# A change to a kernel

A Trainium2 kernel in raw Bass. Each change is traced through the code before it is run; then its result is given, and at the end why.

## The inputs

From the reference program:

~~~python
D_MODEL = 1024
BATCH = 1
SEQ = 512
DEPTH = 2
N_EVEN = (DEPTH + 1) // 2
N_ODD = DEPTH // 2
NSA_HEADS = 8
HEAD_DIM = 64
KV_GROUPS = 2
HEADS_PER_GROUP = NSA_HEADS // KV_GROUPS
N_BRANCH = 3
CMP_BLOCK = 32
CMP_STRIDE = 16
CMP_HIDDEN = 128
SEL_BLOCK = 64
SEL_TOPK = 8
WINDOW = 512
Q_BLOCK = 128
FORCE_BONUS = 1e4
NEG = -1e30
POOL_WIDTH = D_MODEL // 2
POOL_WINDOWS = (2, 4, 8, 16)
POOL_GROUPS = len(POOL_WINDOWS)
POOL_GROUP_DIM = POOL_WIDTH // POOL_GROUPS
NSA_WIDTH = NSA_HEADS * HEAD_DIM
KV_WIDTH = KV_GROUPS * HEAD_DIM
GATE_WIDTH = NSA_HEADS * N_BRANCH
IN_WIDTH = NSA_WIDTH + N_BRANCH * 2 * KV_WIDTH + GATE_WIDTH + POOL_WIDTH
MIX_WIDTH = NSA_WIDTH + POOL_WIDTH
CONV_WIDTH = 31
FFN_HIDDEN = -(-8 * D_MODEL // (3 * 256)) * 256
DEPTH_2 = 1
GLA_HEADS = 4
GLA_DK = 64
GLA_DV = 128
GLA_QK_DIM = GLA_HEADS * GLA_DK
GLA_V_DIM = GLA_HEADS * GLA_DV
GATE_RANK = 16
GATE_NORMALIZER = 16.0
CHUNK = 64
CONV_DIM = 512
CONV_WIDTH_2 = 3
IN_DIM = sum(IN_SPLITS)
def setup_inputs(seed=0):
    out = dict(first_inputs(seed))
    for name, value in second_inputs(seed + 1).items():
        if name != "x":
            out[name + "_2"] = value
    return out
def setup_inputs(seed=0):
    import zlib
    import numpy as np
    out = dict(_drawn_inputs(seed))
    spreads = {}
    factors = {'cmp_pos_k': 8.0,
     'conv_b_pw1': 3.768,
     'conv_ln_b': 4.489,
     'conv_b_pw2': 2.701,
     'b_gate_2': 3.8,
     'gn_g_2': 3.755,
     'ln3_g_2': 27.76}
    for name, (base, spread) in spreads.items():
        noise = np.random.default_rng([zlib.crc32(name.encode()), seed]).standard_normal(out[name].shape)
        drawn = base * np.exp(spread * noise) if base else spread * noise
        out[name] = __import__('jax').numpy.asarray(drawn.astype(out[name].dtype))
    for name, factor in factors.items():
        out[name] = (out[name] * factor).astype(out[name].dtype)
    return out
~~~

## The kernel

This version passes the check below. Parts that the changes do not touch are left out, as marked.

~~~python
from contextlib import ExitStack
import concourse.bass as bass
from concourse import mybir
F32 = mybir.dt.float32
F32R = mybir.dt.float32r
ALU = mybir.AluOpType
ACT = mybir.ActivationFunctionType
AXX = mybir.AxisListType.X
P = 128
S = 512
TB = S // P
D = 1024
KD = D // P
SLOT = 2048
NH, GR, HPG, DH = 8, 2, 4, 64
NCMP = 31
NCP = 32
FH = 2816
KF = FH // P
KHALF = KF // 2
IN1 = 1816
CONV = 31
CPAD = CONV - 1
PPAD = 16
CH = 64
NCH = S // CH
GH, GDK, GDV = 4, 64, 128
LEVELS = (32, 16, 8, 4, 2, 1)
PHASES = [
# ... lines 30 to 35 left out
N0, T0, F0 = {}, {}, {}
_n = _t = _f = 0
for _name, _c, _per in PHASES:
    N0[_name], T0[_name], F0[_name] = _n, _t, _f
    _n, _t = _n + _c, _t + int(_c * _per)
    _f += _c if _per == 2 else 0
NPANEL, NTILE = _n, _t
PARAMS = [("mix_norm", 16), ("ffn_norm", 16), ("final_norm", 8), ("ln1_g_2", 8), ("ln2_g_2", 8), ("ln3_g_2", 8),
          ("lnf_g_2", 8), ("pool_scale", 4), ("conv_b_pw1", 16), ("conv_b_dw", 8), ("conv_ln_g", 8),
          ("conv_ln_b", 8), ("conv_b_pw2", 8), ("b_gate_2", 2), ("gn_g_2", 1)]
COL = {}
# ... lines 47 to 54 left out
NORMS = [COL["mix_norm"], COL["ffn_norm"], COL["mix_norm"] + 8, COL["ffn_norm"] + 8, COL["final_norm"],
# ... lines 56 to 58 left out
OFF = {3: 0, 2: 512, 0: 896, 1: 1024}
class Chain:
    def __init__(self, eng, sem):
        self.eng, self.sem, self.base, self.j = eng, sem, 0, 0
    def link(self, ins):
        ins.then_inc(self.sem, 1)
        self.j += 1
        self.eng.wait_ge(self.sem, self.base + self.j)
    def loop(self, i, per):
        self.before = self.base + self.j
        self.base, self.j, self.per = i * per + self.before, 0, per
    def done(self, count):
        assert self.j == self.per, self.j
        self.base, self.j = self.before + count * self.per, 0
def program(nc, t):
    ctx = ExitStack()
    with ctx:
        def sb(name, shape, dt=F32):
            return ctx.enter_context(nc.sbuf_tensor(name, shape, dt))
        sems = {}
        def sem(name):
            if name not in sems:
                sems[name] = ctx.enter_context(nc.semaphore(name))
            return sems[name]
# ... lines 83 to 88 left out
        rstd = sb("rstd", [P, S])
# ... lines 90 to 100 left out
        def region(parts):
            got = []
            with ExitStack() as r:
                for name, shape, dt in parts:
                    got.append(r.enter_context(nc.sbuf_tensor(name, shape, dt)))
            return got
        xt, prow = region([("xt", [P, TB, D], F32), ("prow", [P, 4, P], F32)])
        (q_sb, k_sb, vf, v_tm, cmp_hi, cmp_lo, g_tm, kbd, vbd, ghid, w2c, cvalid, pinv, up,
         wsum, dist, slopes, slope_st, biast, q_st, s_sb, pt, acc, mx, nmx, sm, rec, rg, otmp, cmx, csm,
         ) = region([
             ("q_sb", [P, HPG, S], F32), ("k_sb", [P, 2, S], F32), ("vf", [P, 2, S], F32),
             ("v_tm", [P, 2, TB, P], F32), ("cmp_hi", [P, 16, 62], F32R), ("cmp_lo", [P, 16, 62], F32R),
             ("g_tm", [P, TB, 24], F32), ("kbd", [P, 2 * NCP], F32), ("vbd", [P, GR, HPG * DH], F32),
             ("ghid", [P, 2, 62], F32), ("w2c", [P, 2, DH], F32), ("cvalid", [P, TB, NCP], F32), ("pinv", [P, PPAD], F32), ("up", [P, 4, PPAD + S], F32),
             ("wsum", [P, 2, PPAD + S], F32), ("dist", [P, S], F32), ("slopes", [P, NH], F32), ("slope_st", [P, GR], F32),
             ("biast", [P, 2, S], F32), ("q_st", [P, S], F32), ("s_sb", [P, 2, 1280], F32),
             ("pt", [P, 1280], F32), ("acc", [P, TB, NH * DH], F32), ("mx", [P, 2, TB], F32),
             ("nmx", [P, 2, TB], F32), ("sm", [P, 2, TB], F32), ("rec", [P, TB], F32), ("rg", [P, TB], F32),
             ("otmp", [P, TB, DH], F32), ("cmx", [P, 32], F32), ("csm", [P, 32], F32),
         ])
        pc_t = vf
        gsig = t2[0:24, 0]
        cbias = s_sb[:, 1, 0:TB * 256].rearrange("p (b c) -> p b c", b=TB)
        c2 = acc[:, 0:2, :]
        cmpf = acc[:, 2:4, :].rearrange("p b c -> p (b c)")[:, 0:16 * 62].rearrange("p (k n) -> p k n", k=16)
        kvc = pt[:, 0:2 * S].rearrange("p (j t) -> p j t", j=2)
        hid_hi, hid_lo = region([("hid_hi", [P, KF, S], F32R), ("hid_lo", [P, KF, S], F32R)])
        z, zc, mean, zsum = region([("z", [P, 2, CPAD + S], F32), ("zc", [P, KD, S], F32), ("mean", [P, S], F32),
                                 ("zsum", [P, S], F32)])
        (q2, k2, v2f, v2, gs, cbt, ccx, glr, wgu, la, la2, scan1, bc, qkd, glm, kdt, qe) = region([
            ("q2", [P, 2, S], F32), ("k2", [P, 2, S], F32), ("v2f", [P, GH, S], F32),
            ("v2", [P, TB, GH * GDV], F32), ("gs", [P, GH, S], F32), ("cbt", [P, 4, S], F32),
# ... lines 133 to 142 left out
        ps = [ctx.enter_context(nc.psum_tensor(f"ps{i}", [P, S], F32)) for i in range(8)]
        raw_full = [sem("raw_full0"), sem("raw_full1")]
        hi_done, split_done = sem("hi_done"), sem("split_done")
        panel_done, tile_done, bank_free = sem("panel_done"), sem("tile_done"), sem("bank_free")
        def bank(tile):
            return ps[tile % 4]
        block = ctx.enter_context(nc.Block())
        @block.sync
        def _(sp):
            def load(n, slot, halves):
                if not (isinstance(n, int) and n < 2):
                    sp.wait_ge(split_done, n - 1)
                for dst, src in halves:
                    sp.dma_start(dst, src).then_inc(raw_full[slot], 16)
            def slot8(s):
                return raw[:, s].rearrange("p (k j c) -> p k j c", k=KD, j=2)
            def cols256(w, c0, s):
                v = w.rearrange("(k p) n -> p k n", p=P)
                r = raw[:, s].rearrange("p (k c) -> p k c", k=KD)
                return [(r[:, 0:4, :], v[:, 0:4, c0]), (r[:, 4:8, :], v[:, 4:8, c0])]
            def pair(w, c0, c1, s):
                v = w.rearrange("(k p) n -> p k n", p=P)
                r = slot8(s)
                return [(r[:, :, 0, :], v[:, :, c0]), (r[:, :, 1, :], v[:, :, c1])]
            def straight(name, count, halves):
                for i in range(count):
                    n = N0[name] + i
                    load(n, n % 2, halves(i, n % 2))
            def looped(name, count, halves):
                with sp.Fori(0, count // 2) as i:
                    for j in range(2):
                        n = N0[name] + j
                        load(2 * i + n, n % 2, halves(2 * i + j, n % 2))
# ... lines 176 to 196 left out
            looped("mix", 4, lambda i, s: cols256(t["mix_w_out"][0], bass.ds(i * 256, 256), s))
            def ffn(up, dn, wg, wu, wd, off):
                looped(up, KF, lambda i, s: pair2(wg, bass.ds(i * 128, 128), wu, bass.ds(off + i * 128, 128), s))
                wdv = wd.rearrange("(h k p) n -> p h k n", p=P, h=2)
                r = [raw[:, s, 0:KHALF * P].rearrange("p (k c) -> p k c", k=KHALF) for s in range(2)]
                n = N0[dn]
                with sp.Fori(0, KD) as m:
                    for h in range(2):
                        s = (n + h) % 2
                        load(2 * m + n + h, s, [
                            (r[s][:, 0:6, :], wdv[:, h, 0:6, bass.ds(m * P, P)]),
                            (r[s][:, 6:KHALF, :], wdv[:, h, 6:KHALF, bass.ds(m * P, P)])])
            def pair2(wa, c0, wb, c1, s):
                r = slot8(s)
                return [(r[:, :, 0, :], wa.rearrange("(k p) n -> p k n", p=P)[:, :, c0]),
                        (r[:, :, 1, :], wb.rearrange("(k p) n -> p k n", p=P)[:, :, c1])]
# ... lines 213 to 228 left out
            def ple(i, s):
                r = raw[:, s, 0:1280].rearrange("p (k c) -> p k c", c=P)
                return [(r[:, 0:8], t["w_ple_gate_2"][0].rearrange("(k p) n -> p k n", p=P)[:, :, bass.ds(i * P, P)]),
                        (r[:, 8:10], t["w_ple_proj_2"][0].rearrange("(k p) n -> p k n", p=P)[:, :, bass.ds(i * P, P)])]
# ... lines 233 to 238 left out
        def _(pool):
# ... lines 240 to 254 left out
            pool.wait_ge(sem("setup_copied"), 1 + KD)
            pool.memset(up[:, :, 0:PPAD], 0.0).then_inc(sem("att_zero"), 1)
            pool.memset(kbd[:, :], 0.0).then_inc(sem("att_zero"), 1)
            pool.memset(vbd[:, :, :], 0.0).then_inc(sem("att_zero"), 1)
            for dst, src in ((w2c[:, 0], t["cmp_k_w2"][0]), (w2c[:, 1], t["cmp_v_w2"][0]), (cbias[:, :, :], t["cbias"]),
                             (cvalid[:, :, :], t["cvalid"]), (dist[:, :], t["dist"]), (slopes[:, :], t["slopes"]),
                             (pinv[:, :], t["pinv"])):
                pool.dma_start(dst, src).then_inc(sem("att_consts"), 16)
            pool.wait_ge(sem("att_consts"), 16 * 7)
            pool.wait_ge(sem("att_zero"), 1)
            own = Chain(pool, sem("pool_seq"))
            def stage(u, r, g, first):
                if not first:
                    pool.wait_ge(sem("s_ready"), u - 1)
                    pool.wait_ge(sem("nmax_ready"), u - 1)
                h = slice(g * DH, (g + 1) * DH)
                own.link(pool.tensor_copy(slope_st[:, g:g + 1], slopes[:, bass.ds(r + g * HPG, 1)]))
                own.link(pool.tensor_copy(q_st[h, :], q_sb[h, bass.ds(r, 1), :]))
                pool.tensor_tensor(biast[:, g, :], dist[:, :], slope_st[:, g:g + 1].broadcast_to([P, S]), ALU.mult)\
                    .then_inc(sem("staged"), 1)
            def stage_rest(b):
                with pool.Fori(0, HPG - 1) as r:
                    own.loop(r, 2 * GR)
                    for g in range(GR):
                        stage(2 * r + (8 * b + g + 2), r + 1, g, False)
                    own.done(HPG - 1)
            pool.wait_ge(bank_free, T0["q"] + 8)
            for g in range(GR):
                stage(g, 0, g, True)
            for gi in range(4):
                pool.wait_ge(bank_free, T0["u"] + gi + 5)
                src, lo, w = up[:, gi], 0, 2 << gi
                for lev in range(gi + 1):
                    step = 1 << lev
                    lo += step
                    dst = wsum[:, lev % 2]
                    own.link(pool.tensor_tensor(dst[:, lo:], src[:, lo:], src[:, lo - step:PPAD + S - step], ALU.add))
                    src = dst
                pool.tensor_scalar(src[:, PPAD + w:], src[:, PPAD + w:], 1.0 / w, None, ALU.mult)
                own.link(pool.tensor_tensor(src[:, PPAD:PPAD + w], src[:, PPAD:PPAD + w], pinv[:, 0:w], ALU.mult))
                pool.tensor_tensor(up[:, gi, PPAD:], src[:, PPAD:], up[:, gi, PPAD:], ALU.subtract)\
                    .then_inc(sem("d_ready"), 1)
                pool.wait_ge(sem("d_ready"), gi + 1)
            stage_rest(0)
            for g in range(GR):
                stage(8 + g, 0, g, False)
            stage_rest(1)
            pool.wait_ge(bank_free, T0["qk2"] + 4)
            pool.dma_start(wgu[:, :], t["w_gate_up_2"][0]).then_inc(sem("gla_consts"), 16)
            pool.dma_start(glm[:, :, :], t["glm"]).then_inc(sem("gla_consts"), 16)
            pool.memset(scan1[:, :], 1.0).then_inc(sem("gla_set"), 1)
            pool.memset(ccx[:, :, 0:2], 0.0).then_inc(sem("gla_set"), 1)
# ... lines 307 to 312 left out
        def _(act):
            seq = Chain(act, sem("act_seq"))
            def hi(n, i=0):
                act.wait_ge(raw_full[n % 2], 32 * i + 32 * (n // 2 + 2))
                if n >= 2:
                    act.wait_ge(panel_done, 2 * i + (n - 1))
                act.activation(whi[:, n % 2], raw[:, n % 2], ACT.Copy).then_inc(hi_done, 1)
            def square(q, k, src, kk=None):
                if q or k >= 2:
                    act.wait_ge(sem("sq_added"), k + (8 * q - 1))
                act.activation(sq[:, (k if kk is None else kk) % 2], src, ACT.Square).then_inc(sem("sq_ready"), 1)
            def cast(dst, src, name, scale=1.0):
                act.activation(dst, src, ACT.Copy, scale=scale).then_inc(sem(name), 1)
            def gain(q, k):
                return par[:, bass.ds(NORMS[q] + k, 1)]
            def root(q):
                act.wait_ge(sem("sumsq"), q + 1)
                act.activation(rstd[:, :], ps[4][:, :], ACT.Sqrt, bias=(eps5 if q == LN else eps6)[:, :],
                               scale=1.0 / D).then_inc(sem("std_ready"), 1)
# ... lines 332 to 336 left out
            act.wait_ge(sem("setup_copied"), KD + 1)
            for k in range(KD):
                cast(act_hi[:, k], x[:, k], f"xhi{MIX}", gain(MIX, k))
                if k >= 2:
                    square(MIX, k, x[:, k])
            root(MIX)
            for name, count, _ in PHASES[:4]:
                for i in range(count):
                    hi(N0[name] + i + 1)
            hi(N0["gate"] + 1)
            act.wait_ge(bank_free, T0["gate"] + 5)
            act.activation(gsig, t1[0:24, 0], ACT.Sigmoid).then_inc(sem("gate_sig"), 1)
            for i in range(2):
                hi(N0["u"] + i + 1)
            for j, name in enumerate(("ck", "cv")):
                act.wait_ge(sem("cmp_set"), j + 1)
                if j:
                    act.wait_ge(panel_done, N0["cv"])
                cast(cmp_hi[:, :, :], cmpf[:, :, :], "cmp_hi")
                hi(N0[name] + 1)
                act.wait_ge(bank_free, T0[name] + 5)
                act.activation(ghid[:, j], t1[:, j, 0:62], ACT.Gelu_apprx_tanh).then_inc(sem("ghid_ready"), 1)
            act.wait_ge(sem("c_shifted"), 1)
            act.activation(s_sb[:, 0, 0:1024], s_sb[:, 0, 0:1024], ACT.Exp).then_inc(sem("c_exp"), 1)
            act.wait_ge(sem("c_pv"), 2)
            act.activation(acc[:, 1], ps[1][:, :], ACT.Copy)
            act.wait_ge(sem("c_pv"), 4)
            act.activation(acc[:, 3], ps[3][:, :], ACT.Copy).then_inc(sem("pt_a"), 1)
            def exps(u, g):
                act.wait_ge(sem("nmax_ready"), u + 1)
                for qb in range(TB):
                    w = (qb + 1) * P
                    e = s_sb[:, g, OFF[qb]:OFF[qb] + w]
                    ins = act.activation(e, e, ACT.Exp, bias=nmx[:, g, qb:qb + 1], accum_out=sm[:, g, qb:qb + 1])
                ins.then_inc(sem("p_ready"), 1)
            def copy_pt(u, g):
                act.wait_ge(sem("pt_ready"), 3 * u + 1)
                act.wait_ge(sem("pv_ready"), u + 1)
                act.activation(pt[:, 0:512], ps[6][:, :], ACT.Copy).then_inc(sem("pt_a"), 1)
                act.wait_ge(sem("pt_ready"), 3 * u + 2)
                act.activation(pt[:, 1024:1280], ps[3 * g + 2][:, 256:512], ACT.Copy).then_inc(sem("pt_a"), 1)
            for b in range(2):
                for g in range(GR):
                    exps(8 * b + g, g)
                with act.Fori(0, HPG - 1) as r:
                    for g in range(GR):
                        copy_pt(2 * r + (8 * b + g), g)
                        exps(2 * r + (8 * b + g + 2), g)
                for g in range(GR):
                    copy_pt(8 * b + 6 + g, g)
            for gi in range(4):
                act.wait_ge(sem("d_ready"), gi + 1)
                cast(act_hi[:, 4 + gi], up[:, gi, PPAD:], "d_hi")
            hi(N0["pool"] + 1)
            for k in range(4):
                act.wait_ge(sem("oT_ready"), k + 1)
                cast(act_hi[:, k], ps[4 + k][:, :], "o_hi")
            for gi in range(4):
                act.wait_ge(bank_free, T0["pool"] + gi + 5)
                cast(act_hi[:, 4 + gi], t1[:, gi % 2], "y_hi")
            def late(q, name, extra=None):
                for i in range(4):
                    hi(N0[name] + i + 1)
                    for k in (2 * i, 2 * i + 1):
                        act.wait_ge(bank_free, T0[name] + k + 5)
                        square(q, k, x[:, k])
                act.wait_ge(panel_done, N0[name] + 4)
                for k in range(KD):
                    cast(act_hi[:, k], x[:, k], f"xhi{q}", gain(q, k))
# ... lines 406 to 481 left out
            for h in range(GH):
                act.wait_ge(sem("go_sum"), h + 1)
                act.wait_ge(sem("go_rstd"), h) if h else None
                act.activation(t3[:, h % 2], ps[h][:, :], ACT.Sqrt, bias=eps6[:, :], scale=1.0 / GDV)\
                    .then_inc(sem("go_std"), 1)
# ... lines 487 to 497 left out
            def ple(i, j, more):
                if more:
                    hi(N0["ple"] + j + 1, i)
                act.wait_ge(bank_free, 4 * i + (T0["ple"] + 2 * j + 5))
                act.activation(t3[:, j], t1[:, j], ACT.Sigmoid).then_inc(sem("ple_sig"), 1)
                act.wait_ge(sem("ple_x"), 2 * i + (j + 1))
                square(OUT, 2 * i + j, x[:, bass.ds(2 * i + j, 1), :], j)
# ... lines 505 to 511 left out
        def _(pe):
            def mm3(out, lhs, rhs, start, stop):
                pe.matmul(out, lhs[0], rhs[0], start=start, stop=False)
                pe.matmul(out, lhs[0], rhs[1], start=False, stop=False)
                return pe.matmul(out, lhs[1], rhs[0], start=False, stop=stop)
            def slot(n, k, width=256, c0=0):
                a = slice(k * width + c0, k * width + c0 + P)
                return whi[:, n % 2, a], wlo[:, n % 2, a]
            def act_k(k):
                return act_hi[:, k], act_lo[:, k]
            def tile(T, i4, lhs, rhs, ks, sig, start=True, stop=True, act_wait=None):
                if start:
                    pe.wait_ge(bank_free, i4 + (T + 1))
                for k in ks:
                    if act_wait:
                        pe.wait_ge(sem(act_wait), k + 1)
                    ins = mm3(bank(T)[:, :], lhs(k), rhs(k), start and k == ks[0], stop and k == ks[-1])
                ins.then_inc(sig, 1)
            def panel2(name, j, i=0, lhs=None, act_wait=None, after=None):
                n, T = N0[name] + j, T0[name] + 2 * j
                pe.wait_ge(split_done, 2 * i + (n + 1))
                for c in range(2):
                    f = lhs(n, c) if lhs else (lambda k: slot(n, k, 256, c * P))
                    tile(T + c, 4 * i, f, act_k, range(KD), panel_done if c else tile_done,
                         act_wait=act_wait if c == 0 else None)
                    if c == 0 and after:
                        after()
            def sumsq(q):
                pe.wait_ge(sem("sq_added"), 8 * q + 8)
                pe.matmul(ps[4][:, :], ones[:, :], sqacc[:, :], start=True, stop=True).then_inc(sem("sumsq"), 1)
            pe.wait_ge(sem("ident_in"), 16)
            pe.wait_ge(sem("x_in"), 16 * TB)
# ... lines 544 to 555 left out
            for i in range(2):
                panel2("q", i, act_wait=f"act{MIX}" if i == 0 else None,
                       after=(lambda: sumsq(MIX)) if i == 0 else None)
            panel2("kvc", 0)
# ... lines 560 to 574 left out
            for j, name in enumerate(("ck", "cv")):
                n, T = N0[name], T0[name]
                pe.wait_ge(split_done, n + 1)
                pe.wait_ge(sem("cmp_lo"), j + 1)
                pe.wait_ge(bank_free, T + 1)
                for k in range(16):
# ... lines 581 to 586 left out
                        .then_inc(sem("kcmp_ready"), 1)
                else:
                    for g in range(GR):
                        ins = pe.matmul(ps[5][0:NCMP, g * DH:(g + 1) * DH], ghid[:, 1, g * NCMP:(g + 1) * NCMP],
                                        w2c[:, 1], start=True, stop=True)
                    ins.then_inc(sem("vcmp_ready"), 1)
            pe.wait_ge(sem("kbd_ready"), 1)
            pe.wait_ge(sem("vbd_ready"), 1)
            pe.wait_ge(bank_free, T0["pool"] + 4)
            for b in range(TB):
                for r in range(HPG):
                    out = ps[b // 2][:, (b % 2) * 256:(b % 2 + 1) * 256].rearrange("p (g r n) -> p g r n", g=GR, r=HPG)
                    ins = pe.matmul(out[:, :, r, :], q_sb[:, r, b * P:(b + 1) * P], kbd[:, :],
                                    start=True, stop=True)
            ins.then_inc(sem("c_scores"), 1)
            pe.wait_ge(sem("c_probs"), 1)
            for g in range(GR):
                for b in range(TB):
                    ins = pe.transpose(ps[6 + g][:, b * P:(b + 1) * P],
                                       s_sb[:, 0, b * 256 + g * P:b * 256 + (g + 1) * P], ident[:, :])
            ins.then_inc(sem("c_pT"), 1)
            pe.wait_ge(sem("c_pT_copied"), 1)
            for b in range(TB):
                for g in range(GR):
                    ins = pe.matmul(ps[b][:, g * 256:(g + 1) * 256], pc_t[:, g, b * P:(b + 1) * P], vbd[:, g],
                                    start=True, stop=True)
                ins.then_inc(sem("c_pv"), 1)
            def scores(u, b, g, first=False):
                pe.wait_ge(sem("staged"), u + 1)
                h = slice(g * DH, (g + 1) * DH)
                for qb, bk, c in ((3, 0, 0), (2, 1, 0), (0, 1, 384), (1, 2, 0)):
                    if qb == 1 and not first:
                        pe.wait_ge(sem("pt_a"), 2 * u - 1)
                    ins = pe.matmul(ps[3 * g + bk][:, c:c + (qb + 1) * P], q_st[h, qb * P:(qb + 1) * P],
                                    k_sb[h, b, 0:(qb + 1) * P], start=True, stop=True)
                ins.then_inc(sem("s_ready"), 1)
            def output(u, b, g, then=None):
                def pT(kb, bk, c):
                    for qb in range(kb, TB):
                        o = OFF[qb] + kb * P
                        ins = pe.transpose(ps[bk][:, c + (qb - kb) * P:c + (qb - kb + 1) * P],
                                           s_sb[:, g, o:o + P], ident[:, :])
                    return ins
                pe.wait_ge(sem("p_ready"), u + 1)
                pe.wait_ge(sem("pt_a"), 2 * u + 1)
                pT(0, 6, 0).then_inc(sem("pt_ready"), 1)
                pT(2, 3 * g + 2, 256).then_inc(sem("pt_ready"), 1)
                pe.wait_ge(sem("pv_out"), u + 1)
                pT(1, 7, 0)
                pT(3, 7, 384).then_inc(sem("pt_ready"), 1)
                if then:
                    then()
                pe.wait_ge(sem("pt_v"), u + 1)
                pe.wait_ge(sem("pt_a"), 2 * u + 3)
                start_of = {0: 0, 1: 512, 3: 896, 2: 1024}
                for qb in range(TB):
                    for kb in range(qb + 1):
                        o = start_of[kb] + (qb - kb) * P
                        ins = pe.matmul(ps[7][:, qb * DH:(qb + 1) * DH], pt[:, o:o + P],
                                        v_tm[:, b, kb, g * DH:(g + 1) * DH], start=kb == 0, stop=kb == qb)
                ins.then_inc(sem("pv_ready"), 1)
            pe.wait_ge(sem("c_done"), 1)
            pe.wait_ge(sem("pt_a"), 1)
            for b in range(2):
                for g in range(GR):
                    scores(8 * b + g, b, g, True)
                with pe.Fori(0, HPG - 1) as r:
                    for g in range(GR):
                        output(2 * r + (8 * b + g), b, g, lambda: scores(2 * r + (8 * b + g + 2), b, g))
                for g in range(GR):
                    output(8 * b + 6 + g, b, g)
            n = N0["pool"]
            pe.wait_ge(split_done, n + 1)
            for gi in range(4):
                pe.wait_ge(sem("d_lo"), gi + 1)
                pe.wait_ge(bank_free, T0["pool"] + gi + 1)
                ins = mm3(bank(T0["pool"] + gi)[:, :], slot(n, gi, P), act_k(4 + gi), True, True)
            ins.then_inc(panel_done, 1)
# ... lines 665 to 674 left out
            def ffn(f, q, up_, dn):
                panel2(up_, 0, act_wait=f"act{q}", after=lambda: sumsq(q))
                panel2(up_, 1)
                with pe.Fori(1, KF // 2) as i:
# ... lines 679 to 690 left out
            ffn(0, FFN1, "up1", "dn1")
            panel2("pw1", 0, act_wait=f"act{CONVIN}", after=lambda: sumsq(CONVIN))
            panel2("pw1", 1)
            with pe.Fori(1, 4) as i:
                for j in range(2):
                    panel2("pw1", j, i)
            pe.wait_ge(sem("zsum_ready"), 1)
            pe.matmul(ps[5][:, :], ones[:, :], zsum[:, :], start=True, stop=True).then_inc(sem("zmean_ready"), 1)
            sumsq(LN)
            panel2("pw2", 0, act_wait="zlo")
# ... lines 701 to 705 left out
            sumsq(FINAL)
            panel2("qk2", 0, act_wait=f"act{GLAIN}", after=lambda: sumsq(GLAIN))
            panel2("qk2", 1)
            for name in ("v2", "g2"):
# ... lines 710 to 730 left out
            def head(h):
                return slice((h % 2) * GDK, (h % 2 + 1) * GDK), h // 2, (h % 2) * 2 + h // 2
# ... lines 733 to 781 left out
            for h in range(GH):
                pe.wait_ge(sem("osq_ready"), h + 1)
                pe.matmul(ps[h][:, :], ones[:, :], osq, start=True, stop=True).then_inc(sem("go_sum"), 1)
            pe.wait_ge(sem("go_lo"), GH)
            pe.wait_ge(sem("yc_lo"), 4)
# ... lines 787 to 790 left out
            def ple(i, j, **kw):
                n, T = N0["ple"] + j, T0["ple"] + 2 * j
                pe.wait_ge(split_done, 2 * i + (n + 1))
                tile(T, 4 * i, lambda k: slot(n, k, P), act_k, range(KD), tile_done, act_wait=kw.get("act_wait"))
                if kw.get("act_wait"):
                    sumsq(PLE)
# ... lines 797 to 822 left out
        def _(ve):
            seq = Chain(ve, sem("dve_seq"))
            def lo(n, i=0):
                ve.wait_ge(hi_done, 2 * i + (n + 1))
                ve.tensor_tensor(wlo[:, n % 2], raw[:, n % 2], whi[:, n % 2].bitcast(F32), ALU.subtract)\
                    .then_inc(split_done, 1)
            def first(name, j, i=0):
                ve.wait_ge(tile_done, 2 * i + (F0[name] + j + 1))
                return bank(T0[name] + 2 * j)
            def second(name, j, i=0):
                ve.wait_ge(panel_done, 2 * i + (N0[name] + j + 1))
                return bank(T0[name] + 2 * j + 1)
            def scaled(dst, src, parts=slice(0, P)):
                ve.tensor_tensor(dst, src[parts, :], rstd[parts, :], ALU.mult).then_inc(bank_free, 1)
            def add_square(q, k, kk=None):
                ve.wait_ge(sem("sq_ready"), k + (8 * q + 1))
                if q or k:
                    ve.wait_ge(sem("sq_added"), k + 8 * q)
                ve.tensor_tensor(sqacc[:, :], sqacc[:, :], sq[:, (k if kk is None else kk) % 2], ALU.add)\
                    .then_inc(sem("sq_added"), 1)
            def gain(q, k):
                return par[:, bass.ds(NORMS[q] + k, 1)]
            def low(dst, src, high, wait, count, sig, scale=None):
                ve.wait_ge(sem(wait), count)
                if scale is None:
                    ve.tensor_tensor(dst, src, high.bitcast(F32), ALU.subtract).then_inc(sem(sig), 1)
                else:
                    ve.scalar_tensor_tensor(out=dst, in0=src, scalar=scale, in1=high.bitcast(F32), op0=ALU.mult,
                                            op1=ALU.subtract).then_inc(sem(sig), 1)
            def low_norm(q, k):
                low(act_lo[:, k], x[:, k], act_hi[:, k], f"xhi{q}", k + 1, f"act{q}", gain(q, k))
            def inv(q):
                ve.wait_ge(sem("std_ready"), q + 1)
                ve.memset(sqacc[:, :], 0.0)
                seq.link(ve.reciprocal(rstd[:, :], rstd[:, :]))
# ... lines 858 to 873 left out
            for i in range(2):
                lo(N0["q"] + i + 1)
                if i == 0:
                    inv(MIX)
                for c in range(2):
                    src = (second if c else first)("q", i)
                    ve.scalar_tensor_tensor(out=q_sb[:, 2 * i + c], in0=src[:, :], scalar=DH ** -0.5, in1=rstd[:, :],
                                            op0=ALU.mult, op1=ALU.mult).then_inc(bank_free, 1)
            lo(N0["kvc"] + 1)
            for j in range(2):
                src = (second if j else first)("kvc", 0)
                scaled(kvc[:, j], src)
            ve.wait_ge(bank_free, T0["kvc"] + 6)
            def spread(j):
                for g in range(GR):
                    for odd in range(2):
                        ins = ve.tensor_copy(c2[odd * DH:(odd + 1) * DH, g, 0:S - odd],
                                             kvc[g * DH:(g + 1) * DH, j, odd:S])
                seq.link(ins)
            def blocks(j):
                pos = par[:, COL["cmp_pos_v" if j else "cmp_pos_k"]:][:, 0:16]
                for g in range(GR):
                    for h in range(2):
                        src = c2[:, g, 16 * h:16 * h + 16 * NCMP].rearrange("p (n l b) -> p l n b", l=8, b=2)[:, :, :, 0]
                        ins = ve.tensor_tensor(cmpf[:, 8 * h:8 * h + 8, g * NCMP:(g + 1) * NCMP], src,
                                               pos[:, 8 * h:8 * h + 8].unsqueeze(2).broadcast_to([P, 8, NCMP]),
                                               ALU.add)
                ins.then_inc(sem("cmp_set"), 1)
            spread(0)
            blocks(0)
            for br, name in enumerate(("kvs", "kvw")):
                lo(N0[name] + 1)
                scaled(k_sb[:, br], first(name, 0))
                src = second(name, 0)
                scaled(vf[:, br], src)
                ve.wait_ge(sem("vT_ready"), br + 1)
                ve.tensor_copy(v_tm[:, br, :, :].rearrange("p k c -> p (k c)"), ps[5 + br][:, :])\
                    .then_inc(sem("v_copied"), 1)
            lo(N0["gate"] + 1)
            ve.wait_ge(panel_done, N0["gate"] + 1)
            scaled(t1[0:24, 0], bank(T0["gate"]), slice(0, 24))
            lo(N0["u"] + 1)
            ve.wait_ge(sem("att_zero"), 3)
            for c in range(2):
                scaled(up[:, c, PPAD:], (second if c else first)("u", 0))
            ve.wait_ge(sem("gT_ready"), 1)
            seq.link(ve.tensor_copy(g_tm[:, :, :].rearrange("p b c -> p (b c)"), ps[7][:, 0:TB * 24]))
            lo(N0["u"] + 2)
            for c in range(2):
                scaled(up[:, 2 + c, PPAD:], (second if c else first)("u", 1))
# ... lines 924 to 931 left out
                ve.tensor_copy(t1[:, j, 0:62], bank(T0[name])[:, 0:62]).then_inc(bank_free, 1)
            ve.wait_ge(sem("kcmp_ready"), 1)
            for g in range(GR):
                ins = ve.tensor_copy(kbd[g * DH:(g + 1) * DH, g * NCP:g * NCP + NCMP],
                                     ps[4][0:DH, g * NCMP:(g + 1) * NCMP])
            ins.then_inc(sem("kbd_ready"), 1)
            ve.wait_ge(sem("vcmp_ready"), 1)
            for g in range(GR):
                for r in range(HPG):
                    ins = ve.tensor_copy(vbd[r * NCP:r * NCP + NCMP, g, r * DH:(r + 1) * DH],
                                         ps[5][0:NCMP, g * DH:(g + 1) * DH])
            ins.then_inc(sem("vbd_ready"), 1)
            ve.wait_ge(sem("att_consts"), 16 * 7)
# ... lines 945 to 951 left out
            def over(v):
                return v.unsqueeze(2).broadcast_to([P, 32, NCP])
            seq.link(ve.tensor_reduce(cmx[:, :], c3, AXX, ALU.max))
            ve.tensor_tensor(c3, c3, over(cmx[:, :]), ALU.subtract).then_inc(sem("c_shifted"), 1)
            ve.wait_ge(sem("c_exp"), 1)
            seq.link(ve.tensor_reduce(csm[:, :], c3, AXX, ALU.add))
# ... lines 958 to 976 left out
            ve.wait_ge(sem("pt_a"), 1)
            def softmax(u, g):
                ve.wait_ge(sem("s_ready"), u + 1)
                ve.wait_ge(sem("staged"), u + 1)
                ve.memset(nmx[:, g, :], 0.0)
                for qb, bk, c in ((3, 0, 0), (2, 1, 0), (0, 1, 384), (1, 2, 0)):
                    w = (qb + 1) * P
                    ins = ve.tensor_tensor_reduce(s_sb[:, g, OFF[qb]:OFF[qb] + w], ps[3 * g + bk][:, c:c + w],
                                                  biast[:, g, S - w:S], 1.0, -3e38, ALU.add, ALU.max,
                                                  mx[:, g, qb:qb + 1])
                seq.link(ins)
                ve.tensor_scalar(nmx[:, g, :], mx[:, g, :], -1.0, None, ALU.mult).then_inc(sem("nmax_ready"), 1)
            def output(u, r, b, g):
                ve.wait_ge(sem("p_ready"), u + 1)
                seq.link(ve.reciprocal(rec[:, :], sm[:, g, :]))
                seq.link(ve.tensor_tensor(rg[:, :].unsqueeze(2), rec[:, :].unsqueeze(2),
                                          g_tm[:, :, bass.ds(3 * r + (12 * g + 1 + b), 1)], ALU.mult))
                ve.wait_ge(sem("pt_ready"), 3 * u + 3)
                ve.tensor_copy(pt[:, 512:1024], ps[7][:, :]).then_inc(sem("pt_v"), 1)
                ve.wait_ge(sem("pv_ready"), u + 2)
                seq.link(ve.tensor_tensor(otmp[:, :, :], ps[7][:, 0:TB * DH].rearrange("p (b d) -> p b d", b=TB),
                                          rg[:, :].unsqueeze(2).broadcast_to([P, TB, DH]), ALU.mult))
                o = acc[:, :, bass.ds(DH * r + g * HPG * DH, DH)]
                ve.tensor_tensor(o, o, otmp[:, :, :], ALU.add).then_inc(sem("pv_out"), 1)
                ve.wait_ge(sem("pv_out"), u + 2)
            for b in range(2):
                for g in range(GR):
                    softmax(8 * b + g, g)
                with ve.Fori(0, HPG - 1) as r:
                    seq.loop(r, 8)
                    for g in range(GR):
                        output(2 * r + (8 * b + g), r, b, g)
                        softmax(2 * r + (8 * b + g + 2), g)
                    seq.done(HPG - 1)
                for g in range(GR):
                    output(8 * b + 6 + g, HPG - 1, b, g)
            for gi in range(4):
                low(act_lo[:, 4 + gi], up[:, gi, PPAD:], act_hi[:, 4 + gi], "d_hi", gi + 1, "d_lo")
            lo(N0["pool"] + 1)
# ... lines 1016 to 1018 left out
            for gi in range(4):
                if gi >= 2:
                    ve.wait_ge(sem("y_hi"), gi - 1)
                ve.tensor_scalar(t1[:, gi % 2], bank(T0["pool"] + gi)[:, :],
                                 par[:, COL["pool_scale"] + gi:COL["pool_scale"] + gi + 1], None, ALU.mult)\
                    .then_inc(bank_free, 1)
                low(act_lo[:, 4 + gi], t1[:, gi % 2], act_hi[:, 4 + gi], "y_hi", gi + 1, "y_lo")
            def late(q, name, bias=None):
                for i in range(4):
                    lo(N0[name] + i + 1)
# ... lines 1029 to 1112 left out
            for k in range(KD + 1):
                if k < KD:
                    if k >= 2:
                        ve.wait_ge(sem("zhi"), k - 1)
                    ve.wait_ge(sem("ln_centered"), k + 1)
                    ve.tensor_tensor(t1[:, k % 2], zc[:, k], rstd[:, :], ALU.mult).then_inc(sem("ln_scaled"), 1)
                if k:
                    low(act_lo[:, k - 1], t3[:, (k - 1) % 2], act_hi[:, k - 1], "zhi", k, "zlo")
# ... lines 1121 to 1131 left out
            for i, dst in enumerate((q2, k2)):
# ... lines 1133 to 1135 left out
                for c in range(2):
                    src = (second if c else first)("qk2", i)
                    ve.scalar_tensor_tensor(out=dst[:, c], in0=src[:, :], scalar=1.0 if i else GDK ** -0.5,
                                            in1=rstd[:, :], op0=ALU.mult, op1=ALU.mult).then_inc(bank_free, 1)
            for name, dst in (("v2", v2f), ("g2", gs)):
                for i in range(2):
# ... lines 1142 to 1235 left out
            for h in range(GH):
                ve.wait_ge(sem("go_std"), h + 1)
                ve.reciprocal(rstd[:, :], t3[:, h % 2]).then_inc(sem("go_rstd"), 1)
                ve.wait_ge(sem("go_rstd"), h + 1)
                seq.link(ve.tensor_tensor(t2[:, h % 2], ps[4 + h][:, :], rstd[:, :], ALU.mult))
# ... lines 1241 to 1252 left out
            def ple(i, j, more):
                if more:
                    lo(N0["ple"] + j + 1, i)
                scaled(t1[:, j], first("ple", j, i))
                src = second("ple", j, i)
                ve.wait_ge(sem("ple_sig"), 2 * i + (j + 1))
                ve.tensor_tensor(t2[:, j], src[:, :], t3[:, j], ALU.mult).then_inc(bank_free, 1)
                ve.wait_ge(bank_free, 4 * i + (T0["ple"] + 2 * j + 6))
                xk = x[:, bass.ds(2 * i + j, 1), :]
                ve.tensor_tensor(xk, xk, t2[:, j], ALU.add).then_inc(sem("ple_x"), 1)
                add_square(OUT, 2 * i + j, j)
# ... lines 1264 to 1276 left out
_CONSTS = ["ident", "dist", "slopes", "cbias", "cvalid", "pinv", "glm"]
_INS = ["x", "mix_norm", "ffn_norm", "nsa_w_in", "cmp_pos_k", "cmp_pos_v", "cmp_k_w1", "cmp_k_w2", "cmp_v_w1",
# ... lines 1279 to 1307 left out
def kernel(**inputs):
# ... lines 1309 to 1314 left out
    for name in _INS + _CONSTS:
        a = _np.ascontiguousarray(consts[name] if name in consts else inputs[name])
        arrays[f"in_{name}_dram"] = a
        tensors[name] = nc.dram_tensor(f"in_{name}_dram", a.shape, mybir.dt.from_np(a.dtype), kind="ExternalInput").ap()
    tensors["out"] = nc.dram_tensor("out_0_dram", (1, S, D), F32, kind="ExternalOutput").ap()
# ... lines 1320 to 1323 left out
~~~

## The check

Each version is built for the chip and then run in the instruction-level simulator with its race detector on. The run must end, and the outputs must be finite and agree with the reference within bounds. A version can fail by a data race, a semaphore race, a deadlock, NaN or inf, wrong values, a read of memory that it has not written, or a refusal by the build. The simulator fills memory that was never written with NaN and refuses most reads of bytes that still belong to an earlier tile.

## Change 1, to the kernel above

~~~diff
--- before.py
+++ after.py
@@ -105,15 +105,17 @@
                     got.append(r.enter_context(nc.sbuf_tensor(name, shape, dt)))
             return got
         xt, prow = region([("xt", [P, TB, D], F32), ("prow", [P, 4, P], F32)])
-        (q_sb, k_sb, vf, v_tm, cmp_hi, cmp_lo, g_tm, kbd, vbd, ghid, w2c, cvalid, pinv, up,
-         wsum, dist, slopes, slope_st, biast, q_st, s_sb, pt, acc, mx, nmx, sm, rec, rg, otmp, cmx, csm,
+        (q_hi, q_lo, k_hi, k_lo, vf, v_tm, cmp_hi, cmp_lo, g_tm, kbd, kbd_hi, kbd_lo, vbd, ghid, w2c, cvalid, pinv, up,
+         wsum, dist, slopes, slope_st, biast, s_sb, pt, acc, mx, nmx, sm, rec, rg, otmp, cmx, csm,
          ) = region([
-             ("q_sb", [P, HPG, S], F32), ("k_sb", [P, 2, S], F32), ("vf", [P, 2, S], F32),
+             ("q_hi", [P, HPG, S], F32R), ("q_lo", [P, HPG, S], F32R), ("k_hi", [P, 2, S], F32R),
+             ("k_lo", [P, 2, S], F32R), ("vf", [P, 2, S], F32),
              ("v_tm", [P, 2, TB, P], F32), ("cmp_hi", [P, 16, 62], F32R), ("cmp_lo", [P, 16, 62], F32R),
-             ("g_tm", [P, TB, 24], F32), ("kbd", [P, 2 * NCP], F32), ("vbd", [P, GR, HPG * DH], F32),
+             ("g_tm", [P, TB, 24], F32), ("kbd", [P, 2 * NCP], F32), ("kbd_hi", [P, 2 * NCP], F32R),
+             ("kbd_lo", [P, 2 * NCP], F32R), ("vbd", [P, GR, HPG * DH], F32),
              ("ghid", [P, 2, 62], F32), ("w2c", [P, 2, DH], F32), ("cvalid", [P, TB, NCP], F32), ("pinv", [P, PPAD], F32), ("up", [P, 4, PPAD + S], F32),
              ("wsum", [P, 2, PPAD + S], F32), ("dist", [P, S], F32), ("slopes", [P, NH], F32), ("slope_st", [P, GR], F32),
-             ("biast", [P, 2, S], F32), ("q_st", [P, S], F32), ("s_sb", [P, 2, 1280], F32),
+             ("biast", [P, 2, S], F32), ("s_sb", [P, 2, 1280], F32),
              ("pt", [P, 1280], F32), ("acc", [P, TB, NH * DH], F32), ("mx", [P, 2, TB], F32),
              ("nmx", [P, 2, TB], F32), ("sm", [P, 2, TB], F32), ("rec", [P, TB], F32), ("rg", [P, TB], F32),
              ("otmp", [P, TB, DH], F32), ("cmx", [P, 32], F32), ("csm", [P, 32], F32),
@@ -123,6 +125,7 @@
         cbias = s_sb[:, 1, 0:TB * 256].rearrange("p (b c) -> p b c", b=TB)
         c2 = acc[:, 0:2, :]
         cmpf = acc[:, 2:4, :].rearrange("p b c -> p (b c)")[:, 0:16 * 62].rearrange("p (k n) -> p k n", k=16)
+        q_f, k_f = up[:, :, PPAD:], wsum[:, :, PPAD:]
         kvc = pt[:, 0:2 * S].rearrange("p (j t) -> p j t", j=2)
         hid_hi, hid_lo = region([("hid_hi", [P, KF, S], F32R), ("hid_lo", [P, KF, S], F32R)])
         z, zc, mean, zsum = region([("z", [P, 2, CPAD + S], F32), ("zc", [P, KD, S], F32), ("mean", [P, S], F32),
@@ -265,24 +268,22 @@
             own = Chain(pool, sem("pool_seq"))
             def stage(u, r, g, first):
                 if not first:
-                    pool.wait_ge(sem("s_ready"), u - 1)
                     pool.wait_ge(sem("nmax_ready"), u - 1)
-                h = slice(g * DH, (g + 1) * DH)
                 own.link(pool.tensor_copy(slope_st[:, g:g + 1], slopes[:, bass.ds(r + g * HPG, 1)]))
-                own.link(pool.tensor_copy(q_st[h, :], q_sb[h, bass.ds(r, 1), :]))
                 pool.tensor_tensor(biast[:, g, :], dist[:, :], slope_st[:, g:g + 1].broadcast_to([P, S]), ALU.mult)\
                     .then_inc(sem("staged"), 1)
             def stage_rest(b):
                 with pool.Fori(0, HPG - 1) as r:
-                    own.loop(r, 2 * GR)
+                    own.loop(r, GR)
                     for g in range(GR):
                         stage(2 * r + (8 * b + g + 2), r + 1, g, False)
                     own.done(HPG - 1)
-            pool.wait_ge(bank_free, T0["q"] + 8)
             for g in range(GR):
                 stage(g, 0, g, True)
             for gi in range(4):
                 pool.wait_ge(bank_free, T0["u"] + gi + 5)
+                if gi == 0:
+                    pool.wait_ge(sem("k_lo"), 2)
                 src, lo, w = up[:, gi], 0, 2 << gi
                 for lev in range(gi + 1):
                     step = 1 << lev
@@ -340,9 +341,16 @@
                 if k >= 2:
                     square(MIX, k, x[:, k])
             root(MIX)
-            for name, count, _ in PHASES[:4]:
-                for i in range(count):
-                    hi(N0[name] + i + 1)
+            for i in range(2):
+                hi(N0["q"] + i + 1)
+                for k in (2 * i, 2 * i + 1):
+                    act.wait_ge(bank_free, T0["q"] + k + 5)
+                    cast(q_hi[:, k], q_f[:, k], "q_hi")
+            hi(N0["kvc"] + 1)
+            for br, name in enumerate(("kvs", "kvw")):
+                hi(N0[name] + 1)
+                act.wait_ge(bank_free, T0[name] + 5)
+                cast(k_hi[:, br], k_f[:, br], "k_hi")
             hi(N0["gate"] + 1)
             act.wait_ge(bank_free, T0["gate"] + 5)
             act.activation(gsig, t1[0:24, 0], ACT.Sigmoid).then_inc(sem("gate_sig"), 1)
@@ -356,6 +364,8 @@
                 hi(N0[name] + 1)
                 act.wait_ge(bank_free, T0[name] + 5)
                 act.activation(ghid[:, j], t1[:, j, 0:62], ACT.Gelu_apprx_tanh).then_inc(sem("ghid_ready"), 1)
+            act.wait_ge(sem("kbd_ready"), 1)
+            cast(kbd_hi[:, :], kbd[:, :], "kbd_hi")
             act.wait_ge(sem("c_shifted"), 1)
             act.activation(s_sb[:, 0, 0:1024], s_sb[:, 0, 0:1024], ACT.Exp).then_inc(sem("c_exp"), 1)
             act.wait_ge(sem("c_pv"), 2)
@@ -376,14 +386,14 @@
                 act.wait_ge(sem("pt_ready"), 3 * u + 2)
                 act.activation(pt[:, 1024:1280], ps[3 * g + 2][:, 256:512], ACT.Copy).then_inc(sem("pt_a"), 1)
             for b in range(2):
-                for g in range(GR):
-                    exps(8 * b + g, g)
+                exps(8 * b, 0)
                 with act.Fori(0, HPG - 1) as r:
                     for g in range(GR):
                         copy_pt(2 * r + (8 * b + g), g)
-                        exps(2 * r + (8 * b + g + 2), g)
-                for g in range(GR):
-                    copy_pt(8 * b + 6 + g, g)
+                        exps(2 * r + (8 * b + g + 1), 1 - g)
+                copy_pt(8 * b + 6, 0)
+                exps(8 * b + 7, 1)
+                copy_pt(8 * b + 7, 1)
             for gi in range(4):
                 act.wait_ge(sem("d_ready"), gi + 1)
                 cast(act_hi[:, 4 + gi], up[:, gi, PPAD:], "d_hi")
@@ -590,14 +600,15 @@
                         ins = pe.matmul(ps[5][0:NCMP, g * DH:(g + 1) * DH], ghid[:, 1, g * NCMP:(g + 1) * NCMP],
                                         w2c[:, 1], start=True, stop=True)
                     ins.then_inc(sem("vcmp_ready"), 1)
-            pe.wait_ge(sem("kbd_ready"), 1)
+            pe.wait_ge(sem("kbd_lo"), 1)
             pe.wait_ge(sem("vbd_ready"), 1)
             pe.wait_ge(bank_free, T0["pool"] + 4)
             for b in range(TB):
                 for r in range(HPG):
                     out = ps[b // 2][:, (b % 2) * 256:(b % 2 + 1) * 256].rearrange("p (g r n) -> p g r n", g=GR, r=HPG)
-                    ins = pe.matmul(out[:, :, r, :], q_sb[:, r, b * P:(b + 1) * P], kbd[:, :],
-                                    start=True, stop=True)
+                    qs = slice(b * P, (b + 1) * P)
+                    ins = mm3(out[:, :, r, :], (q_hi[:, r, qs], q_lo[:, r, qs]), (kbd_hi[:, :], kbd_lo[:, :]),
+                              True, True)
             ins.then_inc(sem("c_scores"), 1)
             pe.wait_ge(sem("c_probs"), 1)
             for g in range(GR):
@@ -611,14 +622,15 @@
                     ins = pe.matmul(ps[b][:, g * 256:(g + 1) * 256], pc_t[:, g, b * P:(b + 1) * P], vbd[:, g],
                                     start=True, stop=True)
                 ins.then_inc(sem("c_pv"), 1)
-            def scores(u, b, g, first=False):
-                pe.wait_ge(sem("staged"), u + 1)
+            q_all = [v[:, :, :].rearrange("p r t -> p (r t)") for v in (q_hi, q_lo)]
+            def scores(u, r, b, g, first=False):
                 h = slice(g * DH, (g + 1) * DH)
                 for qb, bk, c in ((3, 0, 0), (2, 1, 0), (0, 1, 384), (1, 2, 0)):
                     if qb == 1 and not first:
                         pe.wait_ge(sem("pt_a"), 2 * u - 1)
-                    ins = pe.matmul(ps[3 * g + bk][:, c:c + (qb + 1) * P], q_st[h, qb * P:(qb + 1) * P],
-                                    k_sb[h, b, 0:(qb + 1) * P], start=True, stop=True)
+                    qs = bass.ds(r * S + qb * P, P)
+                    ins = mm3(ps[3 * g + bk][:, c:c + (qb + 1) * P], (q_all[0][h, qs], q_all[1][h, qs]),
+                              (k_hi[h, b, 0:(qb + 1) * P], k_lo[h, b, 0:(qb + 1) * P]), True, True)
                 ins.then_inc(sem("s_ready"), 1)
             def output(u, b, g, then=None):
                 def pT(kb, bk, c):
@@ -649,10 +661,10 @@
             pe.wait_ge(sem("pt_a"), 1)
             for b in range(2):
                 for g in range(GR):
-                    scores(8 * b + g, b, g, True)
+                    scores(8 * b + g, 0, b, g, True)
                 with pe.Fori(0, HPG - 1) as r:
                     for g in range(GR):
-                        output(2 * r + (8 * b + g), b, g, lambda: scores(2 * r + (8 * b + g + 2), b, g))
+                        output(2 * r + (8 * b + g), b, g, lambda: scores(2 * r + (8 * b + g + 2), r + 1, b, g))
                 for g in range(GR):
                     output(8 * b + 6 + g, b, g)
             n = N0["pool"]
@@ -877,8 +889,10 @@
                     inv(MIX)
                 for c in range(2):
                     src = (second if c else first)("q", i)
-                    ve.scalar_tensor_tensor(out=q_sb[:, 2 * i + c], in0=src[:, :], scalar=DH ** -0.5, in1=rstd[:, :],
+                    ve.scalar_tensor_tensor(out=q_f[:, 2 * i + c], in0=src[:, :], scalar=DH ** -0.5, in1=rstd[:, :],
                                             op0=ALU.mult, op1=ALU.mult).then_inc(bank_free, 1)
+                for k in (2 * i, 2 * i + 1):
+                    low(q_lo[:, k], q_f[:, k], q_hi[:, k], "q_hi", k + 1, "q_lo")
             lo(N0["kvc"] + 1)
             for j in range(2):
                 src = (second if j else first)("kvc", 0)
@@ -903,9 +917,10 @@
             blocks(0)
             for br, name in enumerate(("kvs", "kvw")):
                 lo(N0[name] + 1)
-                scaled(k_sb[:, br], first(name, 0))
+                scaled(k_f[:, br], first(name, 0))
                 src = second(name, 0)
                 scaled(vf[:, br], src)
+                low(k_lo[:, br], k_f[:, br], k_hi[:, br], "k_hi", br + 1, "k_lo")
                 ve.wait_ge(sem("vT_ready"), br + 1)
                 ve.tensor_copy(v_tm[:, br, :, :].rearrange("p k c -> p (k c)"), ps[5 + br][:, :])\
                     .then_inc(sem("v_copied"), 1)
@@ -914,6 +929,7 @@
             scaled(t1[0:24, 0], bank(T0["gate"]), slice(0, 24))
             lo(N0["u"] + 1)
             ve.wait_ge(sem("att_zero"), 3)
+            ve.wait_ge(sem("q_lo"), 4)
             for c in range(2):
                 scaled(up[:, c, PPAD:], (second if c else first)("u", 0))
             ve.wait_ge(sem("gT_ready"), 1)
@@ -935,6 +951,7 @@
                 ins = ve.tensor_copy(kbd[g * DH:(g + 1) * DH, g * NCP:g * NCP + NCMP],
                                      ps[4][0:DH, g * NCMP:(g + 1) * NCMP])
             ins.then_inc(sem("kbd_ready"), 1)
+            low(kbd_lo[:, :], kbd[:, :], kbd_hi[:, :], "kbd_hi", 1, "kbd_lo")
             ve.wait_ge(sem("vcmp_ready"), 1)
             for g in range(GR):
                 for r in range(HPG):
@@ -986,13 +1003,15 @@
                                                   mx[:, g, qb:qb + 1])
                 seq.link(ins)
                 ve.tensor_scalar(nmx[:, g, :], mx[:, g, :], -1.0, None, ALU.mult).then_inc(sem("nmax_ready"), 1)
-            def output(u, r, b, g):
+            def output(u, r, b, g, then=None):
                 ve.wait_ge(sem("p_ready"), u + 1)
                 seq.link(ve.reciprocal(rec[:, :], sm[:, g, :]))
                 seq.link(ve.tensor_tensor(rg[:, :].unsqueeze(2), rec[:, :].unsqueeze(2),
                                           g_tm[:, :, bass.ds(3 * r + (12 * g + 1 + b), 1)], ALU.mult))
                 ve.wait_ge(sem("pt_ready"), 3 * u + 3)
                 ve.tensor_copy(pt[:, 512:1024], ps[7][:, :]).then_inc(sem("pt_v"), 1)
+                if then:
+                    then()
                 ve.wait_ge(sem("pv_ready"), u + 2)
                 seq.link(ve.tensor_tensor(otmp[:, :, :], ps[7][:, 0:TB * DH].rearrange("p (b d) -> p b d", b=TB),
                                           rg[:, :].unsqueeze(2).broadcast_to([P, TB, DH]), ALU.mult))
@@ -1005,8 +1024,7 @@
                 with ve.Fori(0, HPG - 1) as r:
                     seq.loop(r, 8)
                     for g in range(GR):
-                        output(2 * r + (8 * b + g), r, b, g)
-                        softmax(2 * r + (8 * b + g + 2), g)
+                        output(2 * r + (8 * b + g), r, b, g, lambda: softmax(2 * r + (8 * b + g + 2), g))
                     seq.done(HPG - 1)
                 for g in range(GR):
                     output(8 * b + 6 + g, HPG - 1, b, g)
~~~

### Trace

1. Hunks, in order.
- Region: `q_sb`, `k_sb`, `q_st` go; `q_hi`, `q_lo`, `k_hi`, `k_lo`, `kbd_hi`, `kbd_lo` (F32R) come.
- Aliases `q_f = up[:, :, PPAD:]`, `k_f = wsum[:, :, PPAD:]`.
- Pool `stage`: the `s_ready` wait, the q copy and one link go; `own.loop(r, GR)`; the `bank_free` wait before the first stages goes; a wait `k_lo >= 2` is added.
- Act: casts to q_hi, k_hi, kbd_hi; `exps` of the next unit moves behind `copy_pt`.
- PE: waits `kbd_lo`; compressed scores and `scores` use `mm3`; the `staged` wait goes; the q slice becomes dynamic.
- DVE: q and k go to q_f and k_f; `low` calls added; wait `q_lo >= 4`; `softmax` moves inside `output`.

2. Space. Removed: 8192 + 4096 + 2048 = 14336 B. Added: 16384 + 8192 + 512 = 25088 B. The rest of the attention region: vf and v_tm 8192, cmp 7936, g_tm 384, kbd 256, vbd 2048, ghid 496, w2c and cvalid 1024, pinv 64, up 8448, wsum 4224, dist 2048, slopes 40, biast 4096, s_sb 10240, pt 5120, acc 8192, mx/nmx/sm 96, rec/rg 32, otmp 1024, cmx/csm 256, which is 64216. With 25088 that is 89304 B, some 72 B more if padded to 32. `region` closes its stack on return, so regions overlay. The hid region alone is 2*22*512*4 = 90112 B, still larger, so the peak does not grow.

3. Do the new names land on live xt/prow bytes? xt is 0..16384 and prow reaches 18432; q_hi, q_lo and the start of k_hi lie there. q_hi is first written after `bank_free >= T0["q"]+5`, behind q matmuls that need the transposed x. up and wsum lie beyond 18432. Pool's early writes follow `setup_copied`. No overlap remains live.

4. q conversion counts. Tile T is freed at T+5 elsewhere (`T0["gate"] + 5`), so Act's `T0["q"] + k + 5` for k = 0..3 matches q tile k. DVE writes q_f[0], q_f[1], then `low` waits q_hi 1, 2. That wait also orders DVE's own read after its write, since Act cast only after bank_free. i=1: q_hi 3, 4, the same.
Could the new Act waits starve `hi`? Act issues hi(N0q+1) before waiting for tile 0; DVE's `lo(N0["q"]+1)` needs just that, then inv needs root, already issued. PE panel q1 needs only that split. Then Act's hi(N0q+2) waits panel_done for q0, met. For kvs, hi(N0kvs+1) precedes the bank_free wait, DVE's lo is met, the first tile is scaled, Act casts k_hi, DVE passes `k_hi >= br+1`. No cycle.

5. Alias lifetimes. Pool's memset covers `up[:, :, 0:PPAD]`, disjoint from q_f. DVE refills up with u only after `q_lo >= 4`; each low waited on q_hi, so Act's reads have ended too. Pool's first wsum write follows `k_lo >= 2`, and k_lo follows k_hi. wsum's columns below PPAD are read only from those each level wrote: level 0 writes from 1, level 1 reads from 1. Both aliases are protected.

6. kbd. DVE's copies inc `kbd_ready`; Act casts all of kbd. The zero parts come from Pool's memset, which DVE has already awaited by `att_zero >= 3`. DVE's low waits kbd_hi. PE waits `kbd_lo`, an increment DVE makes after q_lo and k_lo in its strict FIFO and after waiting on Act's casts, so all six operands are ordered for PE. Closed by `pe.wait_ge(sem("kbd_lo"), 1)`.

7. Accumulation. By the Trainium skill, a `first_mm` clears the bits of the whole bank, not data. Each `mm3` runs its three matmuls consecutively and finishes before the next start in that bank, so partial sums are not lost: bank 1's 0:384 is complete before 384:512 starts. Output shapes: compressed [128, 2, 32] from rhs 64; scores up to 512 columns, one bank.

8. Removed PE `staged` wait: it also implied nmax_ready u-1, hence that softmax(u-2) had read banks 3g..3g+2. What replaces it? scores(2) runs inside output(0), after `p_ready >= 1`; exps(0) waited `nmax_ready >= 1`. Middle: scores(5) inside output(3), p_ready 4 implies nmax_ready 4. For u=8 with first=True: output(6) and output(7) passed p_ready 7 and 8, and pt_a 15 and 17, so Act's copies from ps[2] and ps[5] are over. For u=0, 1: c_done covers DVE's copies of ps[0], ps[2], and pt_a 1 covers Act's copies of ps[1], ps[3]. All bank reuse stays ordered.

9. Pool stage. stage(2) waits nmax_ready 1, so softmax(0) has read biast[0]; softmax(0) itself waited staged 1, so slope_st's reader finished. stage(8) waits nmax_ready 7, the softmax(6) count. Links per trip: one per g, 2 = GR, the assertion holds. The first stages need only dist and slopes, covered by `att_consts` 112.

10. Act order. exps(0); r=0: copy(0), exps(1), copy(1), exps(2); r=1: copy(2), exps(3), copy(3), exps(4); r=2 ends at exps(6); tail copy(6), exps(7), copy(7). Halves: exps(2r+8b+g+1) with 1-g is right for even and odd units. p_ready counts stay sequential.

11. DVE order and a possible cycle. DVE output(0): p_ready 1, pt_ready 3, pt_v, then softmax(2) needs s_ready 3 and staged 3. PE issues scores(2) after pt_ready 3; its qb=1 part waits pt_a 3, which copy_pt(0) gives before Act blocks in exps(1). exps(1) needs softmax(1), already issued. copy_pt(0)'s `pv_ready >= 1` has its first increment in a left-out part, as before; DVE's u+2 agrees with that base. Staged 3 needs nmax_ready 1. Then PV(0) gives pv_ready 2. Tail: output(6) has no softmax. No cycle.

12. Data under the moved softmax(u+2): s_sb[g] was read by PE transposes(u), which precede s_ready(u+3); nmx[g] was read by exps(u), covered by p_ready u+1; sm[g] is rewritten only by exps(u+2), after nmax_ready(u+3), later than the linked reciprocal; rg and rec are untouched by softmax. ps[7] is not touched by softmax. While DVE reads banks 3g.., PE's next transposes go to 6, 7 and 3(1-g)+2, whose softmax(u+1) was awaited by p_ready u+2. Links per trip: 3 + 1, twice, is 8, as `seq.loop(r, 8)` states.

13. Dynamic slice: (r+1)*512 + qb*128 peaks at 3*512+384+128 = 2048, the merged width. Operands start at partition 0 or 64 on both sides. A register-held offset on an F32R stationary operand has no printed precedent; the Trainium skill does not say it is barred, and this stays a residual risk. The rearranged view is contiguous. `r` and `g` are captured in lambdas called at once.

14. Precision: hi·hi + hi·lo + lo·hi drops only lo·lo, the same scheme as the other projections, so scores stay near fp32.

15. Weighing: no fault found. The riskiest access is scores(u + 2), issued inside output(u), into banks 3g.. without `staged`; `pe.wait_ge(sem("p_ready"), u + 1)` closes it. Remaining doubts are left-out uses of the removed names and the builder's view of the F32R dynamic operand. The forecast is a pass.

Verdict before the run: it passes the check (chance of passing: 84 in 100).

### Result

The version was refused by the build.

~~~text
AssertionError: a register-held lhsT / LDWEIGHTS address is not supported with float32r operands
  line 650, in output: then()
  line 667, in <lambda>: output(2 * r + (8 * b + g), b, g, lambda: scores(2 * r + (8 * b + g + 2), r + 1, b, g))
  line 632, in scores: ins = mm3(ps[3 * g + bk][:, c:c + (qb + 1) * P], (q_all[0][h, qs], q_all[1][h, qs]),
  line 524, in mm3: pe.matmul(out, lhs[0], rhs[0], start=start, stop=False)
~~~

## Trying a fix

Step 13 named this risk. The refused operand is `lhs[0]` at line 524, `q_all[0][h, qs]`, whose `qs` takes `r + 1` from `pe.Fori` at line 667. A repair needs constant stationary addresses; a Python loop on PE alone supplies them without staging copies.

~~~diff
--- before.py
+++ after.py
@@ -663,5 +663,5 @@
                 for g in range(GR):
                     scores(8 * b + g, 0, b, g, True)
-                with pe.Fori(0, HPG - 1) as r:
+                for r in range(HPG - 1):
                     for g in range(GR):
                         output(2 * r + (8 * b + g), b, g, lambda: scores(2 * r + (8 * b + g + 2), r + 1, b, g))
~~~

With `r` a Python integer, `qs` is constant, the form that `scores` with `r` = 0 already got through the build. The three trips issue the same matmuls, waits and increments in the same order, and no `Chain` counts this PE loop. PE's instruction stream grows, while SBUF does not. The refusal came before any simulation, so a race or wrong value may still be hidden, but the recounted waits on `p_ready`, `pt_a` and `kbd_lo` show none. Chance of passing: 86 in 100.

The patched version passed the check.

The pass confirms that constant addresses remove the refusal and that the simulator finds nothing behind it; the patched version was not run on a chip. It cures the fault and keeps the three-term product, the removed q copies and the moved softmax. It gives up PE's run-time loop, so its three trips are written out for each `b`. One correction: line 667 holds the lambda's `r + 1`; `pe.Fori` opens two lines earlier, at 665.

## Why change 1 failed

The rule, known from the build's message, is that a float32r stationary operand needs an address fixed when the kernel is built. Before the change the matmul read `q_st[h, qb * P:(qb + 1) * P]`, a constant slice of an F32 tensor. Pool took the register-held head with `q_sb[h, bass.ds(r, 1), :]` and copied it there, so no register reached PE's operand.

On a chip. The build refuses this version, so no program exists and nothing reaches a chip.

The trace in hindsight. Step 13 went wrong. It computed the range of the slice correctly (2048), met the deciding question, and set it aside as "a residual risk". Step 15 carried that doubt into a forecast of a pass.

The printed code gave a strong hint. The passing kernel staged the selected head with `pool.tensor_copy(q_st[h, :], q_sb[h, bass.ds(r, 1), :])`. The printed F32R stationary slices, such as `whi[:, n % 2, a]` in `slot`, are static even inside `pe.Fori`. Step 1 listed the removal of the q copy, but no step asked what it bought. The exact rule is printed only by the message.

The byte sums of step 2 and the link counts of steps 9 and 12 recount correctly. The patched version keeps the waits that steps 8 and 11 argue from, and it passed with the race detector on, which agrees with both.

To carry over. When a matmul's stationary operand is float32r, check that its address is constant and does not depend on a `Fori` variable or another register; the builder refuses a register-held one. A removed staging copy in front of such a matmul is one place to look.
